# A change to a kernel

A Trainium2 kernel in raw Bass. Each change is traced through the code before it is run; then its result is given, and at the end why.

## The inputs

From the reference program:

~~~python
D_MODEL = 1024
BATCH = 1
SEQ = 1024
DEPTH = 1
DEC_BATCH = 8
DEC_SEQ = 1
PAST_LEN = 8192
PAGE_SIZE = 128
N_META = 16
MIX_WIDTH = D_MODEL
CONV_CH = MIX_WIDTH // 2
CONV_WIDTH = 3
RET_HEADS = 4
QK_DIM = (MIX_WIDTH // 2) // RET_HEADS
V_DIM = (MIX_WIDTH // 2) // RET_HEADS
RET_WIDTH = RET_HEADS * V_DIM
CHUNK = 128
D_FF = 4 * D_MODEL
ROPE_BASE = 10000.0
EPS = 1e-6
IN_WIDTHS = (CONV_CH, CONV_CH, CONV_CH, RET_HEADS * QK_DIM, RET_HEADS * QK_DIM, RET_WIDTH, RET_WIDTH)
IN_TOTAL = sum(IN_WIDTHS)
SPLITS = tuple(int(s) for s in np.cumsum(IN_WIDTHS)[:-1])
kernel_name = "hymba_conv_retention_decode_step"
_drawn_inputs = setup_inputs
def setup_inputs(seed: int = 0) -> dict:
    key = jax.random.key(seed)
    ks = jax.random.split(key, 16)
    f32 = jnp.float32
    return {
        "x_prompt": jax.random.normal(ks[0], (BATCH, SEQ, D_MODEL), f32),
        "x_sample": jax.random.normal(ks[1], (DEC_BATCH, DEC_SEQ, D_MODEL), f32),
        "cache_conv": jax.random.normal(ks[2], (DEPTH, DEC_BATCH, CONV_WIDTH - 1, CONV_CH), f32),
        "state_ret": 0.5 * jax.random.normal(ks[3], (DEPTH, DEC_BATCH, RET_HEADS, QK_DIM, V_DIM), f32),
        "meta_tokens": jax.random.normal(ks[4], (N_META, D_MODEL), f32),
        "norm_mix": 1.0 + 0.02 * jax.random.normal(ks[5], (DEPTH, D_MODEL), f32),
        "w_in": jax.random.normal(ks[6], (DEPTH, D_MODEL, IN_TOTAL), f32) * D_MODEL ** -0.5,
        "conv_w": jax.random.normal(ks[7], (DEPTH, CONV_WIDTH, CONV_CH), f32) * CONV_WIDTH ** -0.5,
        "w_out": jax.random.normal(ks[8], (DEPTH, MIX_WIDTH, D_MODEL), f32) * MIX_WIDTH ** -0.5,
        "norm_mlp": 1.0 + 0.02 * jax.random.normal(ks[9], (DEPTH, D_MODEL), f32),
        "w_up": jax.random.normal(ks[10], (DEPTH, D_MODEL, D_FF), f32) * D_MODEL ** -0.5,
        "w_down": jax.random.normal(ks[11], (DEPTH, D_FF, D_MODEL), f32) * D_FF ** -0.5,
        "norm_final": 1.0 + 0.02 * jax.random.normal(ks[12], (D_MODEL,), f32),
    }
def setup_inputs(seed=0):
    import zlib
    import numpy as np
    out = dict(_drawn_inputs(seed))
    spreads = {}
    factors = {'norm_mlp': 3.573, 'norm_final': 2.859}
    for name, (base, spread) in spreads.items():
        noise = np.random.default_rng([zlib.crc32(name.encode()), seed]).standard_normal(out[name].shape)
        drawn = base * np.exp(spread * noise) if base else spread * noise
        out[name] = __import__('jax').numpy.asarray(drawn.astype(out[name].dtype))
    for name, factor in factors.items():
        out[name] = (out[name] * factor).astype(out[name].dtype)
    return out
~~~

## The kernel

This version passes the check below. Parts that the changes do not touch are left out, as marked.

~~~python
from contextlib import ExitStack
import concourse.bass as bass
import numpy as np
from concourse import mybir
from concourse.alu_op_type import AluOpType as ALU
F32 = mybir.dt.float32
F32R = mybir.dt.float32r
ACT = mybir.ActivationFunctionType
P = 128
D = 1024
META = 16
SEQ = 1024
SAMPLES = 8
# ... lines 14 to 18 left out
KT = D // P
PROMPT = META + SEQ
COLS = PROMPT + SAMPLES
XT = -(-COLS // P)
LAST = COLS - (XT - 1) * P
CHUNKS = XT - 1
SQ = 32
# ... lines 26 to 29 left out
CH = D // 2
# ... lines 31 to 41 left out
HALF = (COLS - META) // 2
TQ = HALF // 2
SEQ_OUT = [(n, l) for n in range(KT) for l in ((0, 1) if n < 4 else (1, 0))]
GROUPS = len(SEQ_OUT)
# ... lines 46 to 48 left out
BANK = (0, 1, 0, 1, 2, 1, 2)
STARTS = (True, True, False, False, True, False, False)
# ... lines 51 to 68 left out
    c0 = META + HALF * half
# ... lines 70 to 82 left out
AHEAD = {}
for _wi in range(5, NW):
    for _i in range(7):
        AHEAD.setdefault(max((3300 + 650 * (_wi - 5) + 55 * _i) // 100, 7 * (_wi - 2) + _i), []).append((_wi, _i))
# ... lines 87 to 93 stand in the diff
EARLY_F, LATE_F = (0, 1, 2, 4, 5, 6), (3, 7)
Y_FREE = {4: 1, 5: 1, 6: 1, 7: 1, 8: 3}
SUM_T, A_T, B_T, C_T, D_T = (7, 10), 8, 11, 12, 13
def dn_cols(ts):
# ... lines 98 to 108 left out
def program(nc, io):
    ctx = ExitStack()
    with ctx:
# ... lines 112 to 119 left out
        def sem(name):
            return ctx.enter_context(nc.semaphore(name))
# ... lines 122 to 140 left out
        OP = 4 * 4 * HALF
# ... lines 142 to 166 left out
        S = at("S", [P], F32, region(512))
# ... lines 168 to 172 left out
        ones = at("ones", [P], F32, region(512))
# ... lines 174 to 188 left out
        o_smp, sq_smp, std_smp, r_smp = (at(n, [SAMPLES], F32, smp + 32 * i) for i, n in enumerate(("o_smp", "sq_smp", "std_smp", "r_smp")))
# ... lines 190 to 207 left out
        up_s = [at(f"up_s{i}", [512], F32, p) for i, p in enumerate((S_NEXT, o2 + 12288, O_END, o2 + 12288 + 2176))]
# ... lines 209 to 223 left out
        FREE = [mid_place(0, j, lo) for j in range(7) for lo in range(2)]
# ... lines 225 to 236 left out
        sq_sum = at("sq_sum", [2, LW], F32, w + OP + 4096)
        sq_last = at("sq_last", [4, LW], F32, FREE[8])
# ... lines 239 to 244 left out
        def late_rows(n, first):
            (r0, l0), (r1, l1) = ACC[n][first], ACC[n][first + 1]
            o0, o1 = (COLS * r + META + HALF * l + EDGE[1] for r, l in ((r0, l0), (r1, l1)))
# ... lines 248 to 251 left out
        def acc(n, which):
            row, half = ACC[n][which]
# ... lines 254 to 262 left out
        pair = [ctx.enter_context(nc.psum_tensor(f"pair{i}", [P, 2, 512], F32)) for i in range(4)]
        bank = [pair[i // 2][:, i % 2, :] for i in range(8)]
        MAIN = bank[0:3]
        O_B, SC_B, KT_B, S_B, SMP_B = bank[3:8]
        XT_B = [(bank[3], bank[4]), (bank[5], bank[6])]
# ... lines 268 to 273 left out
        y_stored = [sem(f"y_stored{i}") for i in range(4)]
# ... lines 275 to 279 left out
        w_gained, w_high, w_ready = sem("w_gained"), sem("w_high"), sem("w_ready")
        main_done, main_read = sem("main_done"), sem("main_read")
        rot_added, q_ready, u_ready, gate_ready = sem("rot_added"), sem("q_ready"), sem("u_ready"), sem("gate_ready")
        conv_done = sem("conv_done")
# ... lines 284 to 290 stand in the diff
        yhi_done, ylo_done = sem("yhi_done"), sem("ylo_done")
        ctail_done, ctailT_done, crows_ready = sem("ctail_done"), sem("ctailT_done"), sem("crows_ready")
        xs_done, h_done, hsq_done, ssq_done = sem("xs_done"), sem("h_done"), sem("hsq_done"), sem("ssq_done")
        sum_done, std2_done, r_moved, rstd2_done = sem("sum_done"), sem("std2_done"), sem("r_moved"), sem("rstd2_done")
# ... lines 295 to 301 left out
        c22_saved, c21_saved = [sem(f"c22_saved{i}") for i in range(2)], [sem(f"c21_saved{i}") for i in range(2)]
        dn_in, dn_sums, dn_high, dn_ready = [sem("dn_in0"), sem("dn_in1")], sem("dn_sums"), sem("dn_high"), sem("dn_ready")
        dn_done, dn_read, a1_copied = sem("dn_done"), sem("dn_read"), sem("a1_copied")
        mid_in, mid_high, mid_ready = [sem(f"mid_in{j}") for j in range(7)], sem("mid_high"), sem("mid_ready")
# ... lines 306 to 312 stand in the diff
        def wait_alone(engine, semaphore, value):
            engine.wait_ge(semaphore, value)
            engine.sem_inc(passed, 1)
        w_in_t = io["w_in"][0].rearrange("(k p) n -> p k n", p=P)
        w_out_t = io["w_out"][0].rearrange("(k p) n -> p k n", p=P)
        w_up_t = io["w_up"][0].rearrange("(k p) n -> p k n", p=P)
        w_down_t = io["w_down"][0].rearrange("(k p) n -> p k n", p=P)
        xp, xs, meta = io["x_prompt"][0], io["x_sample"], io["meta_tokens"]
# ... lines 321 to 330 left out
        SUM_B = bank[1]
# ... lines 332 to 338 left out
        def _(sp):
# ... lines 340 to 345 left out
            def load_x(i):
# ... lines 347 to 351 left out
                if i == 0:
                    sp.dma_start(x_raw[:, s, 0:CH], xp[0:P, 0:CH]).then_inc(x_half, 16)
                    sp.dma_start(ident[:, :], io["ident"]).then_inc(ident_in, 16)
# ... lines 355 to 368 left out
            sp.dma_start(prm_raw[GMLP:GMLP + KT, :], io["norm_mlp"].rearrange("l (k p) -> (l k) p", p=P)).then_inc(prm_in, 16)
            sp.dma_start(prm_raw[CW:CW + 12, :], io["conv_w"].rearrange("l r (c p) -> (l r c) p", p=P)).then_inc(prm_in, 16)
            sp.dma_start(prm_raw[CACHE:PROWS, :], io["cache_conv"].rearrange("l b r (c p) -> (l b r c) p", p=P)).then_inc(prm_in, 16)
# ... lines 372 to 379 left out
            sp.dma_start(cosr[:, :], io["cos_t"]).then_inc(tab_in, 16)
            sp.dma_start(sinr[:, :], io["sin_t"]).then_inc(tab_in, 16)
            sp.dma_start(mask[:, :, :], io["mask_t"]).then_inc(tab_in, 16)
            sp.dma_start(dec[:, :, :], io["dec_t"]).then_inc(tab_in, 16)
            sp.dma_start(hsc[:, :, :], io["hsc_t"]).then_inc(tab_in, 16)
            sp.dma_start(io["new_conv_sample"][0, :, 0, :], io["cache_conv"][0, :, 1, :]).then_inc(conv_out, 16)
# ... lines 386 to 455 left out
            def store_row(q, j):
                which = (0, 6, 2).index(j)
                sp.wait_ge(mid_set, 4 * q + which + 1)
                sp.dma_start(m_dram[q, :, j, :], hid_half(j, 0)).then_inc((first_saved, c22_saved, c21_saved)[which][q % 2], 16)
# ... lines 460 to 485 left out
            def load_h(n, i):
                which = (1, 0, 3, 2)[i]
                f, l = n + 4 * (which // 2), which % 2
# ... lines 489 to 540 left out
            sp.dma_start(gain_f[:, :], io["norm_final"].unsqueeze(0).to_broadcast([P, D])).then_inc(norm_in, 16)
            for i, (l, c0, c1) in enumerate(FINAL):
# ... lines 543 to 545 left out
                r0 = HALF * (l or 0) + c0
                if l is None:
                    for half in range(2):
                        r0 = HALF * half + c0
                        sp.dma_start(io["y_prompt"][0, r0:r0 + n, :], y[n * half:n * half + n, :]).then_inc(y_stored[i % 4], 16)
                elif i == FIRST_LATE:
                    for part in range(2):
                        sp.wait_ge(f_ready, FIRST_LATE + part + 1)
                        sp.dma_start(io["y_prompt"][0, r0:r0 + n, CH * part:CH * part + CH], y[0:n, CH * part:CH * part + CH]).then_inc(y_stored[i % 4], 16)
                elif i == len(FINAL) - 1:
                    sp.wait_ge(f_ready, FIRST_LATE + 5)
                    sp.dma_start(io["y_prompt"][0, r0:r0 + n, 0:CH], y[0:n, 0:CH]).then_inc(y_stored[i % 4], 16)
                else:
# ... lines 559 to 568 stand in the diff
            sp.wait_ge(S_out, 16 * HEADS + 16)
        @block.gpsimd
        def _(pool):
            g = nc.gpsimd
            def gain(slot, loaded, gtile, ktiles=KT, k0=0):
# ... lines 574 to 576 left out
                g.tensor_tensor(wt, wt, gb, ALU.mult).then_inc(w_gained, 1)
# ... lines 578 to 586 left out
            def head(h, last):
                for n in range(INUNITS):
# ... lines 589 to 592 left out
                    if n < 2:
                        for t in range(NT):
# ... lines 595 to 598 left out
                            g.tensor_tensor(dst[:, a0:a1], rot1[:, s, 0:a1 - a0], rot2[:, s, 0:a1 - a0], ALU.add).then_inc(rot_added, 1)
# ... lines 600 to 616 left out
            def residual(n):
                g.tensor_tensor(hid[:, n, META:COLS], x_hi[:, n, META:COLS], x_lo[:, n, META:COLS], ALU.add).then_inc(xs_done, 1)
            def up_sum(u, i):
# ... lines 620 to 632 left out
                if i == 0:
                    g.tensor_tensor(sums[0][:, :], a21, a22, ALU.add).then_inc(up_sums, 1)
# ... lines 635 to 655 left out
            def down_sum(wi):
# ... lines 657 to 664 left out
                g.tensor_tensor(dn_s[0][:, :, :], a21, a22, ALU.add).then_inc(dn_sums, 1)
# ... lines 666 to 679 left out
            def close(q):
                b, n, ts = DN[q]
                c0, c1 = dn_cols(ts)
                for which, seen in ((2, 1), (1, 2), (3, 5)):
                    if which == 3 and q >= NW:
                        add_squares(q - NW)
                    pool.wait_ge(dn_read, 7 * q + (seen if q >= NW else 7))
                    c = acc(n, which)[:, c0:c1]
                    g.tensor_tensor(c, c, a1[:, n, c0:c1], ALU.add).then_inc(closed, 1)
                if q == ND - 1:
                    add_last()
            def add_squares(n):
                for pair_ in ((1,) if n == 0 else (0, 1)):
                    m = 2 * n + pair_
                    pool.wait_ge(hsq_done, GROUPS + m + 1)
                    if m > 1:
                        pool.wait_ge(ssq_done, GROUPS - 2 + m - 1)
                    g.tensor_tensor(sq_sum[:, :, :], sq_sum[:, :, :], sq_part[(m + 1) % 2][:, :, :], ALU.add).then_inc(ssq_done, 1)
            def add_last():
                pool.wait_ge(hsq_done, GROUPS + 7)
                pool.wait_ge(ssq_done, GROUPS - 2 + 5)
                g.tensor_tensor(sq_sum[:, 0, :], sq_sum[:, 0, :], sq_last[:, 0, :], ALU.add).then_inc(ssq_done, 1)
            def gather(n):
                for which in range(4):
                    l = which % 2
                    g.tensor_copy(rest_f[:, n + 4 * (which // 2), 4 * l:4 * l + 4], acc(n, which)[:, 2 * P:EDGE[1]]).then_inc(gathered, 1)
# ... lines 706 to 711 left out
            pool.wait_ge(d_half, 1)
            g.tensor_tensor(y_out[0][:, CH:D], y_out[0][:, CH:D], gain_f[:, CH:D], ALU.mult).then_inc(d_half, 1)
        @block.scalar
        def _(act):
            s = nc.scalar
            def high(slot, dst_slot, used, dst=w_hi):
                if used is not None:
                    act.wait_ge(main_done, used)
                s.activation(dst[:, dst_slot, :], w_raw[:, slot, :], ACT.Copy).then_inc(w_high, 1)
            act.dma_start(prm_raw[GMIX:GMIX + KT, :], io["norm_mix"].rearrange("l (k p) -> (l k) p", p=P)).then_inc(norm_in, 16)
            act.sem_inc(state_out, 16)
            act.sem_inc(S_out, 16)
            def x_high(i, halves=(0, 1)):
# ... lines 725 to 729 left out
                for hf in halves:
                    act.wait_ge(xT_done, 2 * min(i, BLK[0]) + hf + 1)
                    src = XT_B[i % 2][hf][:, :].rearrange("p (k c) -> p k c", c=P)[:, :, 0:rows_of(i)]
                    if i == XT - 1:
                        s.activation(x_end[:, 4 * hf:4 * hf + 4, 0:LAST], src, ACT.Copy)
                        s.activation(x_end[:, 4 * hf:4 * hf + 4, LAST:32], src[:, :, 0:32 - LAST], ACT.Copy)
                        for c0, c1, r0 in ENDS:
                            ins = s.activation(x_hi[:, 4 * hf:4 * hf + 4, c0:c1], src[:, :, r0:r0 + c1 - c0], ACT.Copy)
                    else:
                        ins = s.activation(x_hi[:, 4 * hf:4 * hf + 4, c0:c1], src, ACT.Copy)
                    ins.then_inc(xhi_done, 1)
            for i in range(XT):
# ... lines 742 to 759 left out
                act.wait_ge(x_in[i % 3], 16 * (i // 3 + 1) + 16 * (i == XT - 1))
                s.activation(q_dec[0:rows, 0:D], x_raw[0:rows, i % 3, :], ACT.Square, accum_out=ssq_x[0:rows, i:i + 1]).then_inc(ssqx_done, 1)
                act.wait_ge(ssqx_done, i + 1)
# ... lines 763 to 768 stand in the diff
            act.wait_ge(prm_ready, 3)
# ... lines 770 to 777 stand in the diff
            act.dma_start(io["v_smp"], v[META:LAST, XT - 1, :]).then_inc(vs_out, 16)
            def retention(h, step):
                if step > 0:
                    c = step - 1
# ... lines 782 to 795 left out
            def y_high(parts, l):
                c0, c1 = cols(l)
                for k0, k1 in parts:
                    ins = s.activation(y_hi[:, k0:k1, l, :], y_raw[:, k0:k1, c0:c1], ACT.Copy)
                ins.then_inc(yhi_done, 1)
            def head(h, last):
                for n in range(INUNITS):
                    if n + 1 < INUNITS or not last:
                        act.wait_ge(w_gained, INUNITS * h + n + 2)
                    else:
                        act.wait_ge(raw_in[0], 16 * (LOADS_OUT[0] + 1))
                    high((n + 1) % 3 if n + 1 < INUNITS else 0, (n + 1) % 2, G_HEAD * h + (G_IN + NT * n))
                    for t in range(NT):
# ... lines 809 to 821 left out
                        if j == 11:
                            act.wait_ge(state_new, h + 1)
                            act.dma_start(io["new_ret_sample"][0, :, bass.ds(h, 1), :, :].rearrange("b h d e -> d (b h) e"), state[:, :, :]).then_inc(state_out, 16)
                        if j == 12:
                            s.activation(std_o[:, 0:CHUNKS], ms_o[:, 0:CHUNKS], ACT.Sqrt, scale=1.0 / DK, bias=eps).then_inc(std_ready, 1)
                            act.wait_ge(S_ready, 9 * h + 9)
                            act.dma_start(io["new_ret_prompt"][0, 0, bass.ds(h, 1), :, :].rearrange("h d e -> (h d) e"), S[:, :]).then_inc(S_out, 16)
# ... lines 829 to 840 left out
                if last:
                    for l in range(2):
                        y_high(Y_PARTS[0], l)
                        if l == 0:
                            act.wait_ge(y_ready, 2 * h + 4)
# ... lines 846 to 854 left out
            act.dma_start(io["new_conv_prompt"][0, 0, :, :], c_rows[0:2, :]).then_inc(conv_out, 16)
            act.dma_start(io["new_conv_sample"][0, :, 1, :], c_rows[2:2 + SAMPLES, :]).then_inc(conv_out, 16)
            def square(gi):
# ... lines 858 to 861 left out
                if gi > 2:
                    act.wait_ge(ssq_done, gi - 2)
                s.activation(ssq_h[:, l, :] if n == 0 else h_sq[:, :], hid_half(n, l), ACT.Square).then_inc(hsq_done, 1)
# ... lines 865 to 886 left out
            def std_rows(t):
                act.wait_ge(sum_done, t + 1)
                if t == 1:
                    act.wait_ge(ssq_done, GROUPS - 2)
                for l in range(2):
                    ins = s.activation(std_row[t][0:1, l, :], pair[3][SQ * l:SQ * l + 1, l, 0:TQ], ACT.Sqrt, scale=1.0 / D, bias=eps[SQ * l:SQ * l + 1, :])
                ins.then_inc(std2_done, 1)
# ... lines 894 to 908 left out
            for gi in range(GROUPS):
                n, l = SEQ_OUT[gi]
                if gi % 2 == 0 and n + 1 < KT:
                    act.wait_ge(raw_in[(n + 1) % 2], 16 * (LOADS_OUT[(n + 1) % 2] + (n + 1) // 2 + 1))
                    high((n + 1) % 2, (n + 1) % 2, G_OUT + 3 * n)
# ... lines 914 to 925 left out
            def down_split(wi, i):
                n = dn_slot(wi)
                if wi == 0:
                    act.wait_ge(up_done, 7 * LASTU + i // 2 + 1)
                elif wi < 5:
                    act.wait_ge(dn_done, 7 * (wi - 1) + i + 1)
                elif wi == 5:
                    act.wait_ge(dn_read, 7 * 4)
                elif n < 2:
                    act.wait_ge(dn_done, 7 * (wi - 2) + i + 1)
                else:
                    act.wait_ge(dn_done, 7 * (NW - 4))
                if i in (0, 2, 5):
                    act.wait_ge(dn_in[wi % 2], 64 * (wi // 2 + 1))
                    src = dn_raw[wi % 2][:, 2 * A_OP[i][0] + A_OP[i][1], :, :]
                else:
                    act.wait_ge(dn_sums, 4 * wi + A_OP[i] + 1)
                    src = dn_s[A_OP[i]][:, :, :]
                s.activation(dn_hi[n][i][:, :, :], src, ACT.Copy).then_inc(dn_high, 1)
# ... lines 945 to 949 left out
            def squared(q, which):
                act.wait_ge(up_scaled, 4 * q + which + 1)
                x = (hid_half(0, 0), hid_half(6, 0), hid_half(2, 0), hid_half(3, 1))[which]
# ... lines 953 to 957 left out
            for q in range(UNITS):
                for i in range(7):
# ... lines 960 to 978 left out
                        s.activation(hid_half(0, 0).rearrange("p (t c) -> p t c", c=TQ), pair[0][:, :, 0:TQ], ACT.Copy).then_inc(x_copied, 1)
                    if q and i == 2:
                        squared(q, 0)
                    if q < LASTU:
# ... lines 983 to 991 stand in the diff
                        squared(0, 0)
                        squared(0, 1)
                    if q == 0 and i < 2:
# ... lines 995 to 998 left out
            for q, (b, n, ts) in enumerate(DN):
                for i in range(7):
# ... lines 1001 to 1007 left out
                    if q < 4:
                        down_split(q + 1, i)
                    else:
                        for wi, j in AHEAD.get(7 * q + i, ()):
                            down_split(wi, j)
                    if q == 0 and i == 6:
                        squared(LASTU, 3)
            def piece_squares(n):
                act.wait_ge(closed, 3 if n == 0 else 12 + 3 * n)
                act.wait_ge(dn_read, 7 * (NW - 3 if n == 0 else NW + n))
                for half in range(2):
                    m = 2 * n + half
                    if m > 2:
                        act.wait_ge(ssq_done, GROUPS - 2 + m - 2)
                    to = sq_part[(m + 1) % 2] if m else sq_sum
                    for src, rows in late_rows(n, 2 * half):
                        ins = s.activation(to[:, rows, :], src, ACT.Square)
                    ins.then_inc(hsq_done, 1)
            def last_square(at_):
                which = LAST_ORDER[at_]
                if which:
                    act.wait_ge(closed, 18 + (2, 1, 3).index(which) + 1)
                act.wait_ge(dn_read, 7 * (ND - 1) + LAST_READ[at_])
                s.activation(sq_last[:, which, :], acc(3, which)[:, EDGE[1]:EDGE[2]], ACT.Square).then_inc(hsq_done, 1)
            def late_std(j):
                act.wait_ge(fT_done, SUM_T[j])
                s.activation(std_l[:, 2 * j:2 * j + 2], SUM_B[:, 2 * j:2 * j + 2], ACT.Sqrt, scale=1.0 / D, bias=eps).then_inc(fstd_done, 1)
            piece_squares(0)
            for i in range(REST + 1):
# ... lines 1037 to 1040 left out
                    piece_squares(2)
                act.wait_ge(fT_done, i + 1)
                s.activation(sq_f[0:rows, :, :], final_bank(i)[0:rows, :, :], ACT.Square, accum_out=ssq_f[0:rows, i % 2:i % 2 + 1]).then_inc(fsq_done, 1)
                act.wait_ge(fsq_done, i + 1)
# ... lines 1045 to 1054 stand in the diff
            act.wait_ge(frstd_done, FIRST_LATE + 2)
            act.wait_ge(fT_done, D_T)
            act.wait_ge(y_stored[0], 16 * Y_FREE[END])
            s.activation(y_out[0][:, CH:D], final_bank(END)[:, 1, :], ACT.Copy, scale=rstd_l[:, 3:4]).then_inc(d_half, 1)
            act.wait_ge(d_half, 2)
            act.dma_start(io["y_prompt"][0, HALF * l + c0:HALF * l + c1, CH:D], y_out[0][0:c1 - c0, CH:D]).then_inc(y_stored[0], 16)
        @block.vector
        def _(dve):
# ... lines 1063 to 1066 left out
            dve.sem_inc(y_ready, 2)
            d.memset(eps, EPS).then_inc(const_set, 1)
            d.memset(ones[:, :], 1.0).then_inc(const_set, 1)
            d.memset(rstd_x[:, XT - 1:XT], 0.0).then_inc(const_set, 1)
            def read_v(i):
# ... lines 1072 to 1075 left out
                if i == XT - 1:
                    d.tensor_copy(vt[0:rows, :], MAIN[i % 3][32:32 + rows, :]).then_inc(pack_ready, 1)
                    dve.wait_ge(pack_ready, 3)
                    d.tensor_tensor(vt[0:rows, :], src, vt[0:rows, :], ALU.add).then_inc(pack_ready, 1)
# ... lines 1080 to 1089 left out
            for g in range(4):
# ... lines 1091 to 1095 left out
                else:
                    d.tensor_tensor(fold, fold, rows, ALU.add)
                    d.tensor_tensor(pick, pick, some, ALU.add).then_inc(const_set, 1)
                dve.wait_ge(const_set, 4 + g)
            def x_low(i, halves=(0, 1)):
# ... lines 1101 to 1105 left out
                for hf in halves:
                    dve.wait_ge(xhi_done, 2 * i + hf + 1)
                    src = XT_B[i % 2][hf][:, :].rearrange("p (k c) -> p k c", c=P)[:, :, 0:rows_of(i)]
                    if i == XT - 1:
                        d.tensor_tensor(x_end[:, 4 * hf:4 * hf + 4, 32:32 + LAST], src, x_end[:, 4 * hf:4 * hf + 4, 0:LAST], ALU.subtract).then_inc(pack_ready, 1)
                        for c0, c1, r0 in ENDS:
                            ins = d.tensor_tensor(x_lo[:, 4 * hf:4 * hf + 4, c0:c1], src[:, :, r0:r0 + c1 - c0], x_hi[:, 4 * hf:4 * hf + 4, c0:c1], ALU.subtract)
                    else:
                        ins = d.tensor_tensor(x_lo[:, 4 * hf:4 * hf + 4, c0:c1], src, x_hi[:, 4 * hf:4 * hf + 4, c0:c1], ALU.subtract)
                    ins.then_inc(xlo_done, 1)
# ... lines 1116 to 1143 left out
            def retention(h, step):
# ... lines 1145 to 1148 left out
                elif step > 0:
                    dve.wait_ge(Sinc_done, 9 * h + step + 1)
                    dve.wait_ge(S_ready, 9 * h + step)
                    d.scalar_tensor_tensor(out=S[:, :], in0=S[:, :], scalar=hsc[:, bass.ds(h, 1), GAMP:GAMP + 1].rearrange("p a b -> p (a b)"),
                                           in1=S_B[:, 0:P], op0=ALU.mult, op1=ALU.add).then_inc(S_ready, 1)
# ... lines 1154 to 1464 left out
            def final_norm(i, part=None):
                rows, j = final_rows(i), i % 2
                if part in (None, 0, 2):
                    dve.wait_ge(fstd_done, i + 1)
# ... lines 1469 to 1472 left out
                    if i >= 4:
                        dve.wait_ge(y_stored[i % 4], 16 * Y_FREE[i])
# ... lines 1475 to 1478 left out
                elif part < 2:
                    f0, f1 = CH * part, CH * part + CH
                    ins = d.scalar_tensor_tensor(out=y_out[i % 4][0:rows, f0:f1], in0=final_bank(i)[0:rows, part, :], scalar=rstd_f[0:rows, j:j + 1],
                                                 in1=gain_f[0:rows, f0:f1], op0=ALU.mult, op1=ALU.mult)
                    if part or i == len(FINAL) - 1:
                        ins.then_inc(f_ready, 1)
            def late_norm(i, turned_, part=None):
                dve.wait_ge(fT_done, turned_)
                if part != 1:
                    dve.wait_ge(y_stored[i % 4], 16 * Y_FREE[i])
                h0, h1 = (0, 2) if part is None else (part, part + 1)
                j = i - FIRST_LATE
# ... lines 1491 to 1493 left out
            def late_rstd(j):
                dve.wait_ge(fstd_done, FIRST_LATE + j + 1)
                d.reciprocal(rstd_l[:, 2 * j:2 * j + 2], std_l[:, 2 * j:2 * j + 2]).then_inc(frstd_done, 1)
                dve.wait_ge(frstd_done, FIRST_LATE + j + 1)
            for q, (b, n, ts) in enumerate(DN):
# ... lines 1499 to 1501 left out
                for p, i in enumerate(SPREAD if len(ts) == 1 else IN_TURN):
# ... lines 1503 to 1523 left out
                    elif b == 0 and i in (1, 2, 3, 5):
                        k = (1, 2, 3, 5).index(i)
                        dve.wait_ge(h_back[k], 16 * n + 16)
                        d.tensor_tensor(to, src, split(h_in[:, k, :]), ALU.add).then_inc(dn_read, 1)
                    else:
# ... lines 1529 to 1534 left out
                        d.tensor_tensor(to, src, to, ALU.add).then_inc(dn_read, 1)
# ... lines 1536 to 1540 left out
                        mid_sum(LASTU, i)
                    if b < BLOCKS - 1:
                        for half in range(2):
                            if 7 * n + i - half in MID_LOW[b > 0]:
# ... lines 1545 to 1550 stand in the diff
            late_rstd(1)
            late_norm(FIRST_LATE + 1, B_T)
            late_norm(FIRST_LATE + 2, C_T)
            late_norm(FIRST_LATE + 3, D_T, 0)
        @block.tensor
        def _(pe):
            m_ = nc.tensor
            def three(out, pairs, waits=None, middle=None):
                for i, (sh, sl, mh, ml) in enumerate(pairs):
                    if waits and i in waits:
                        pe.wait_ge(*waits[i])
                    m_.matmul(out, sh, mh, start=i == 0, stop=False)
                    m_.matmul(out, sh, ml, start=False, stop=False)
                    ins = m_.matmul(out, sl, mh, start=False, stop=i == len(pairs) - 1)
                    if middle and i == len(pairs) // 2 - 1:
                        middle()
                return ins
            def transposes(i, ks=range(KT)):
# ... lines 1569 to 1573 left out
                for k in ks:
# ... lines 1575 to 1578 left out
                    ins = m_.transpose(XT_B[i % 2][k // 4][:, P * (k % 4):P * (k % 4) + rows], x_raw[0:rows, i % 3, P * k:P * k + P], ident[0:rows, 0:rows])
                    if k % 4 == 3:
                        ins.then_inc(xT_done, 1)
            def v_rows(i):
# ... lines 1583 to 1587 left out
                if i == XT - 1:
                    pe.wait_ge(pack_ready, 2)
                    for k in range(KT):
                        m_.matmul(MAIN[i % 3][0:56, :], x_end[:, k, :], wv_hi[:, k, :], start=k == 0, stop=False, skip_group_check=True)
                    for k in range(KT):
                        ins = m_.matmul(MAIN[i % 3][0:LAST, :], x_end[:, k, 0:LAST], wv_lo[:, k, :], start=False, stop=k == KT - 1, skip_group_check=True)
                    ins.then_inc(main_done, 1)
                    return
                out = MAIN[i % 3][:, :]
                if i == 0:
                    for k in range(KT):
                        if k == 1:
                            transposes(0, range(4, KT))
                        if k == KT - 2:
                            pe.wait_ge(prm_in, 48)
                            m_.transpose(SMP_B[:, 0:PROWS], prm_raw[0:PROWS, :], ident[0:PROWS, 0:PROWS]).then_inc(prm_t, 1)
# ... lines 1604 to 1606 left out
                        m_.matmul(out, x_hi[:, k, c0:c1], wv_hi[:, k, :], start=k == 0, stop=False)
                        m_.matmul(out, x_lo[:, k, c0:c1], wv_hi[:, k, :], start=False, stop=False)
                        if k:
                            pe.wait_ge(w_ready, k)
                            m_.matmul(out, x_hi[:, k - 1, c0:c1], wv_lo[:, k - 1, :], start=False, stop=False)
                    pe.wait_ge(w_ready, KT)
                else:
                    for k in range(KT):
                        m_.matmul(out, x_hi[:, k, c0:c1], wv_hi[:, k, :], start=k == 0, stop=False)
                        m_.matmul(out, x_lo[:, k, c0:c1], wv_hi[:, k, :], start=False, stop=False)
                        if k < KT - 1:
                            m_.matmul(out, x_hi[:, k, c0:c1], wv_lo[:, k, :], start=False, stop=False)
                m_.matmul(out, x_hi[:, KT - 1, c0:c1], wv_lo[:, KT - 1, :], start=False, stop=True).then_inc(main_done, 1)
            def keep_warm(n):
                for _ in range(n):
                    m_.matmul(MAIN[2][:, 0:P], ones[:, :], ones[:, :], start=True, stop=True)
# ... lines 1623 to 1627 left out
            m_.transpose(SMP_B[:, 0:KT], prm_raw[0:KT, :], ident[0:KT, 0:KT]).then_inc(prm_t, 1)
            keep_warm(WARM[1])
            for i in range(XT):
# ... lines 1631 to 1633 left out
                if i == XT - 2:
                    pe.wait_ge(rstdx_done, XT)
                    m_.transpose(SMP_B[0:XT, 0:P], rstd_x, ident[:, :]).then_inc(prm_t, 1)
# ... lines 1637 to 1639 left out
            def retention(h, step):
                if step == 0:
                    pe.wait_ge(ktok_ready, 2 * h + 1)
                    wait_alone(pe, vtail_ready, h + 1)
                    m_.matmul(S_B[:, 0:P], k_meta[:, :], v_tail[:, :], start=True, stop=True).then_inc(Sinc_done, 1)
# ... lines 1645 to 1663 left out
            def head(h, last):
                for n in range(INUNITS):
                    pe.wait_ge(w_ready, INUNITS * h + (U_IN + n + 1))
                    for t in range(NT):
# ... lines 1668 to 1674 left out
                        if j == 15:
                            def middle():
                                pe.wait_ge(smp_read, 2 * h + 1)
                                m_.matmul(SMP_B[:, SAMPLES:2 * SAMPLES], ones[:, :], sq_smp[:, :], start=True, stop=True).then_inc(smp_done, 1)
# ... lines 1679 to 1681 left out
                        if j == 12:
                            pe.wait_ge(state_new, h + 1)
                            pe.wait_ge(rot_added, 6 * h + 6)
                            for g in range(4):
                                ins = m_.matmul(KT_B[SQ * g:SQ * g + SQ, 0:2 * P], q_rot[:, COLS - SQ:COLS], state[:, 2 * g:2 * g + 2, :].rearrange("p b e -> p (b e)"), start=True, stop=True)
                            ins.then_inc(smp_done, 1)
                        if j == 14:
                            pe.wait_ge(masked, 9 * h + 9)
                            m_.matmul(SMP_B[:, 0:SAMPLES], o_ext[:, :], fold, start=True, stop=True).then_inc(smp_done, 1)
# ... lines 1691 to 1695 left out
            for h in range(HEADS):
                ins = m_.transpose(SMP_B[0:2 + SAMPLES, P * h:P * h + P], c_tail[:, h, :], ident[:, :])
            ins.then_inc(ctailT_done, 1)
            def out_tile(j):
# ... lines 1700 to 1706 left out
                elif j < 6:
                    pe.wait_ge(y_ready, 2 * HEADS + 2)
# ... lines 1709 to 1711 left out
                for idx, k in enumerate(K_ORDER):
# ... lines 1713 to 1716 left out
                    m_.matmul(to, sh, mh, start=idx == 0, stop=False)
                    m_.matmul(to, sh, ml, start=False, stop=False)
                    ins = m_.matmul(to, sl, mh, start=False, stop=idx == KT - 1)
                ins.then_inc(main_done, 1)
            def row_sums(t):
                pe.wait_ge(ssq_done, GROUPS - 2)
# ... lines 1723 to 1725 left out
                for l in range(2):
                    ins = m_.matmul(pair[3][SQ * l:SQ * l + SQ, l, 0:TQ], ones[:, 0:SQ], ssq_h[:, l, TQ * t:TQ * t + TQ], start=True, stop=True)
                ins.then_inc(sum_done, 1)
            for j in range(TILES):
                out_tile(j)
            def product(to, shs, sls, mhs, mls, i):
                last = len(mhs) - 1
                more = not STARTS[i]
                for k in range(len(mhs)):
                    m_.matmul(to, shs[k], mhs[k], start=STARTS[i] and k == 0, stop=False, skip_group_check=more)
                    m_.matmul(to, shs[k], mls[k], start=False, stop=False, skip_group_check=more)
                    ins = m_.matmul(to, sls[k], mhs[k], start=False, stop=k == last, skip_group_check=more)
                return ins
            for q in range(UNITS):
                for i in range(7):
# ... lines 1741 to 1762 left out
                    for t in range(2):
                        ins = product(pair[BANK[i]][:, t, 0:TQ], [up_hi[i][:, k, :] for k in range(4)], [up_lo[i][:, k, :] for k in range(4)],
                                      [b_hi[i][:, k, TQ * t:TQ * t + TQ] for k in range(4)], [b_lo[i][:, k, TQ * t:TQ * t + TQ] for k in range(4)], i)
                    ins.then_inc(up_done, 1)
# ... lines 1767 to 1779 stand in the diff
                if early:
                    pe.wait_ge(closed, 18)
                    pe.wait_ge(dn_read, 7 * (ND - 1))
                else:
                    pe.wait_ge(closed, 12 if i < FIRST_LATE else 21 if FINAL[i][0] else 19)
                if i in (2, 3, 4, 5):
                    pe.wait_ge(f_ready, i - 1)
                if i == FIRST_LATE and not early:
                    pe.wait_ge(dn_read, 7 * ND - 1)
                if i == FIRST_LATE + 1:
                    pe.wait_ge(dn_read, 7 * ND - 0)
                if i == FIRST_LATE + 2:
                    pe.wait_ge(dn_read, 7 * ND)
                    pe.wait_ge(fstd_done, FIRST_LATE + 2)
                if i == FIRST_LATE + 3:
# ... lines 1795 to 1797 left out
                for f in fs:
                    src = rest_f[:, f, :] if l is None else acc(f % 4, 2 * (f // 4) + l)[:, c0:c1]
                    ins = m_.transpose(final_bank(i)[0:final_rows(i), f // 4, P * (f % 4):P * (f % 4) + P], src, ident[:, :])
                ins.then_inc(fT_done, 1)
            for q, (b, n, ts) in enumerate(DN):
                wi = q if q < NW else q - 3
                for p, i in enumerate(SPREAD if len(ts) == 1 else IN_TURN):
# ... lines 1805 to 1830 left out
                    for t in ts:
                        c0, c1 = dn_cols(ts) if len(ts) == 1 else (TQ * t, TQ * t + TQ)
                        ins = product(half_bank(q, i)[:, 0:c1 - c0] if len(ts) == 1 else pair[BANK[i]][:, t, 0:TQ], [dn_hi[wn][i][:, k, :] for k in range(2)], [dn_lo[wn][i][:, k, :] for k in range(2)],
                                      [m_hi[b % 2][i][:, k, c0:c1] for k in range(2)], [m_lo[b % 2][i][:, k, c0:c1] for k in range(2)], i)
                    ins.then_inc(dn_done, 1)
                    if (q, p) in FINAL_AT:
                        final_transposes(FINAL_AT[(q, p)])
                    if (q, p) == EARLY_AT:
                        final_transposes(FIRST_LATE, EARLY_F, True)
            token_sums(0)
            final_transposes(FIRST_LATE, LATE_F)
            final_transposes(FIRST_LATE + 1, range(4))
            token_sums(1)
            final_transposes(FIRST_LATE + 1, range(4, KT))
            final_transposes(FIRST_LATE + 2)
            final_transposes(FIRST_LATE + 3)
def tables():
    f = np.float32
    inv = (f(1) / np.power(f(10000), np.arange(0, DK, 2, dtype=f) / f(DK))).astype(f)
    pos = np.concatenate([np.arange(PROMPT, dtype=f), np.full(SAMPLES, PAST, f)])
# ... lines 1851 to 1857 left out
    for h, g in enumerate(gamma):
# ... lines 1859 to 1874 left out
_OUTS = {
    "y_prompt": (1, SEQ, D),
# ... lines 1877 to 1882 left out
def kernel(**inputs):
# ... lines 1884 to 1886 left out
    arrays, io = {}, {}
# ... lines 1888 to 1891 left out
    for name, a in arrays.items():
        io[name[:-5]] = nc.dram_tensor(name, a.shape, mybir.dt.from_np(a.dtype), kind="ExternalInput").ap()
    for name, shape in _OUTS.items():
        io[name] = nc.dram_tensor(name + "_dram", shape, F32, kind="ExternalOutput").ap()
    io["v_smp"] = nc.dram_tensor("v_smp_dram", (SAMPLES, CH), F32, kind="Internal").ap()
# ... lines 1897 to 1899 left out
~~~

## The check

Each version is built for the chip and then run in the instruction-level simulator with its race detector on. The run must end, and the outputs must be finite and agree with the reference within bounds. A version can fail by a data race, a semaphore race, a deadlock, NaN or inf, wrong values, a read of memory that it has not written, or a refusal by the build. The simulator fills memory that was never written with NaN and refuses most reads of bytes that still belong to an earlier tile.

## Change 1, to the kernel above

~~~diff
--- before.py
+++ after.py
@@ -87,7 +87,7 @@
 EDGE = (0, 2 * P + 4, HALF)
 LATE_L = (1, 0)
 LAST_ORDER, LAST_READ = (0, 3, 1, 2), (4, 5, 6, 7)
-GROUP, GROUP_AT = ((3, 1), (2,)), (9, 10)
+LATE_ADDED = (2, 3)
 LW = EDGE[2] - EDGE[1]
 FINAL = [(l, c, c + P) for l in range(2) for c in (0, P)] + [(None, 2 * P, EDGE[1]), (1, EDGE[1], 388), (1, 388, HALF), (0, EDGE[1], 388), (0, 388, HALF)]
 REST, FIRST_LATE = 4, 5
@@ -284,7 +284,7 @@
         score_done, masked, ktok_ready = sem("score_done"), sem("masked"), sem("ktok_ready")
         turned = sem("turned")
         o_done, o_read, Sinc_done, S_ready = sem("o_done"), sem("o_read"), sem("Sinc_done"), sem("S_ready")
-        std_ready, o_normed, yT_done, y_ready = sem("std_ready"), sem("o_normed"), sem("yT_done"), sem("y_ready")
+        std_ready, o_normed, y_ready = sem("std_ready"), sem("o_normed"), sem("y_ready")
         ksmp_ready, state_dec, state_new = sem("ksmp_ready"), sem("state_dec"), sem("state_new")
         smp_done, smp_read = sem("smp_done"), sem("smp_read")
         silu_done, vtail_ready = sem("silu_done"), sem("vtail_ready")
@@ -306,7 +306,7 @@
         h_back, closed, gathered = [sem(f"h_back{i}") for i in range(4)], sem("closed"), sem("gathered")
         fT_done, fsq_done, fstd_done, frstd_done, f_ready = (sem(n) for n in (
             "fT_done", "fsq_done", "fstd_done", "frstd_done", "f_ready"))
-        d_half = sem("d_half")
+        d_half, late_added = sem("d_half"), sem("late_added")
         dve_own, passed = sem("dve_own"), sem("passed")
         def stores(passes, parity):
             return 16 * ((passes + 1 - parity) // 2)
@@ -559,10 +559,12 @@
                     if i > FIRST_LATE:
                         sp.wait_ge(f_ready, i + 2)
                     more = SAMPLES if l and c1 == HALF else 0
-                    sp.dma_start(io["y_prompt"][0, r0:r0 + n - more, :], y[0:n - more, :]).then_inc(y_stored[i % 4], 16)
+                    full = n - 2 * more
+                    sp.dma_start(io["y_prompt"][0, r0:r0 + full, :], y[0:full, :]).then_inc(y_stored[i % 4], 16)
                     if more:
+                        sp.dma_start(io["y_prompt"][0, r0 + full:r0 + n - more, :], y[full:n - more, :]).then_inc(y_stored[i % 4], 16)
                         sp.dma_start(io["y_sample"].rearrange("b s d -> (b s) d"), y[n - more:n, :]).then_inc(y_stored[i % 4], 16)
-            for i, count in enumerate((5, 3, 3, 2)):
+            for i, count in enumerate((5, 3, 4, 2)):
                 sp.wait_ge(y_stored[i], 16 * count)
             sp.wait_ge(conv_out, 48)
             sp.wait_ge(state_out, 16 * HEADS + 16)
@@ -763,6 +765,8 @@
                 if i == 0:
                     act.wait_ge(const_set, 2)
                 s.activation(std_x[0:rows, i:i + 1], ssq_x[0:rows, i:i + 1], ACT.Sqrt, scale=1.0 / D, bias=eps[0:rows, :]).then_inc(stdx_done, 1)
+            act.wait_ge(w_gained, 1)
+            high(0, 0, None)
             act.wait_ge(rstdx_done, XT)
             act.wait_ge(prm_t, 3)
             s.activation(r_rows[0:XT, :], SMP_B[0:XT, 0:P], ACT.Copy).then_inc(prm_ready, 1)
@@ -770,8 +774,6 @@
             act.dma_start(rx_dram[META:PROMPT].rearrange("(c p) -> c p", p=P), r_rows[0:CHUNKS, :]).then_inc(rx_moved, 16)
             for c0, c1, r0 in ENDS:
                 act.dma_start(rx_dram[c0:c1].unsqueeze(0), r_rows[CHUNKS:XT, r0:r0 + c1 - c0]).then_inc(rx_moved, 16)
-            act.wait_ge(w_gained, 1)
-            high(0, 0, None)
             act.wait_ge(rx_moved, 48)
             act.dma_start(rstd_b[:, :], rx_dram[0:COLS].unsqueeze(0).to_broadcast([P, COLS])).then_inc(rx_moved, 16)
             act.wait_ge(main_read, G_IN)
@@ -983,9 +985,13 @@
                         for u, j in SPLITS.get((q, i), ((q + 1, i),)):
                             up_split(u, j)
                     else:
+                        if i == 5:
+                            down_split(0, 5)
+                            down_split(0, 6)
                         for j in ((), (0,), (1,), (2,), (3,), (4, 5), ())[i]:
                             mid_split(j)
-                        down_split(0, i)
+                        if i < 5:
+                            down_split(0, i)
                     if q and i in (4, 5):
                         squared(q, i - 3)
                     if q == 0 and i == 6:
@@ -1045,10 +1051,9 @@
                 if i >= 2:
                     act.wait_ge(frstd_done, i - 1)
                 s.activation(std_f[0:rows, i % 2:i % 2 + 1], ssq_f[0:rows, i % 2:i % 2 + 1], ACT.Sqrt, scale=1.0 / D, bias=eps[0:rows, :]).then_inc(fstd_done, 1)
-            for i in range(3):
+            for i in range(4):
                 last_square(i)
             late_std(0)
-            last_square(3)
             late_std(1)
             END = len(FINAL) - 1
             l, c0, c1 = FINAL[END]
@@ -1545,6 +1550,14 @@
                                 mid_low(7 * (b + 1) + MID_LOW[b > 0][7 * n + i - half], half)
                     if (q, p) in NORM_AT:
                         final_norm(*NORM_AT[(q, p)])
+            for i in range(1, 4):
+                which = LAST_ORDER[i]
+                total = sq_sum[:, which % 2, :]
+                dve.wait_ge(hsq_done, GROUPS + 7 + i)
+                dve.wait_ge(ssq_done, GROUPS - 2 + 6)
+                if i > 1:
+                    dve.wait_ge(late_added, i - 1)
+                d.tensor_tensor(total, total, sq_last[:, which, :], ALU.add).then_inc(late_added, 1)
             late_rstd(0)
             late_norm(FIRST_LATE, A_T, 0)
             late_norm(FIRST_LATE, A_T, 1)
@@ -1767,13 +1780,12 @@
                     if q == 0 and i < 2:
                         row_sums(i)
             def token_sums(j):
-                pe.wait_ge(ssq_done, GROUPS - 2 + (6 if LATE_L[j] == 0 else 5))
-                pe.wait_ge(hsq_done, GROUPS + GROUP_AT[j])
+                pe.wait_ge(late_added, LATE_ADDED[j])
+                if j:
+                    pe.wait_ge(fstd_done, FIRST_LATE + 1)
                 for tile in range(2):
                     c0, c1 = (c - EDGE[1] for c in FINAL[FIRST_LATE + 2 * j + tile][1:])
-                    src = [sq_sum[:, LATE_L[j], c0:c1]] + [sq_last[:, which, c0:c1] for which in GROUP[j]]
-                    for k, sq in enumerate(src):
-                        ins = m_.matmul(SUM_B[:, 2 * j + tile:2 * j + tile + 1], sq, ones[:, 0:1], start=k == 0, stop=k == len(src) - 1)
+                    ins = m_.matmul(SUM_B[:, 2 * j + tile:2 * j + tile + 1], sq_sum[:, LATE_L[j], c0:c1], ones[:, 0:1], start=True, stop=True)
                 ins.then_inc(fT_done, 1)
             def final_transposes(i, fs=range(KT), early=False):
                 l, c0, c1 = FINAL[i]
~~~

### Trace

1. Hunks in order.
- H1: `GROUP, GROUP_AT` replaced by `LATE_ADDED = (2, 3)`.
- H2: semaphore `yT_done` removed.
- H3: semaphore `late_added` added.
- H4: the SP store of the tile holding the samples is split in two; final `y_stored[2]` count goes from 3 to 4.
- H5, H6: `act.wait_ge(w_gained, 1)` and `high(0, 0, None)` move ahead of the `r_rows` copy.
- H7: at q = LASTU, `down_split(0, 5)` and `down_split(0, 6)` are issued at i = 5 ahead of `mid_split`; touches `dn_hi`, `up_done`, `dn_in`, `dn_sums`, `dn_high`.
- H8: `last_square(3)` moves ahead of `late_std(0)`.
- H9: three VectorE adds of `sq_last` into `sq_sum`; `hsq_done`, `ssq_done`, `late_added`.
- H10: `token_sums` waits on `late_added` and `fstd_done`; one matmul per column of `SUM_B` (bank 1).

2. H1 to H3. The printed uses of `GROUP` and `GROUP_AT` lie in H10 and are removed. No printed line uses `yT_done`; left-out lines cannot be checked. One semaphore leaves and one arrives, so the total is unchanged.

3. H4 shapes. COLS = 1048, HALF = 516, EDGE = (0, 260, 516), LW = 256. FINAL[6] = (1, 388, 516) is the only tile with `more` = 8; n = 128. Then `full` = 112: rows 0:112, rows 112:120, and samples 120:128. DRAM rows r0 = 904 to 1016 and 1016 to 1024: disjoint, and together the old range. With `more` = 0, `full` = n.

4. H4 counts. Slot 2 takes i = 2 (one DMA) and i = 6 (now three): 4, matching `(5, 3, 4, 2)`. Slot 0: 1 + 2 + 1 + ScalarE's 1 = 5. Slot 1: 1 + 2 = 3. Slot 3: 2. Can the wait `16 * Y_FREE[6]` = 16 on `y_stored[2]` be met by the new DMA? The i = 6 stores follow `sp.wait_ge(f_ready, i + 2)`, raised by `late_norm(6)`, which itself follows that wait. Only the i = 2 store can supply the 16. The final wait is for the full 64.

5. H5, H6. Can `w_gained >= 1` depend on ScalarE work now behind it (`prm_ready` 3, the `rx_moved` DMAs)? `gain` needs the mix gains from the first `prm_t` transpose. The waits inside `gain` and its first call are left out. `high(0, 0, None)` writes `w_hi[:, 0, :]` with no `main_done` wait in either position; the waits it now precedes are `rstdx_done`, `prm_t` 3 and `prm_ready` 3. These order the `rstd_x` path; whether `w_hi` shares bytes with a buffer of the x phase is in left-out lines. The order of `w_high` increments is unchanged, since no other `high` lies between the two positions.

6. H7 order. `dn_high` increments stay in order 0 to 6. `down_split(0, 5)` waits `up_done >= 7*LASTU + 3`, and `down_split(0, 6)` waits `7*LASTU + 4`; these are its own waits and travel with it. They ask for products 2 and 3 of the last unit, below what i = 5 could otherwise need. Source of i = 5 is `dn_raw[0]` after `dn_in[0] >= 64`; source of i = 6 is `dn_s` after `dn_sums`.

7. H7 cycle. `down_split(0, 6)` now precedes `mid_split(4)` and `mid_split(5)`. Does GpSimd's `down_sum(0)` wait on those? Its waits and position are left out. `down_split(0, 1)`, `(0, 3)` and `(0, 4)` already take `dn_sums` counts of the same `down_sum(0)` before i = 5, so GpSimd is inside that routine by then. Lost ordering: the waits of `mid_split(4)` and `mid_split(5)` no longer precede the writes of `dn_hi[n][5]` and `dn_hi[n][6]`, nor do those of `squared(q, 2)` and whatever stands at the head of trip i = 6 precede the write of `dn_hi[n][6]`. The placement of `dn_hi` is left out; the printed guard is the `up_done` wait.

8. H8 cycle. `last_square(3)` has which = 2 and waits `closed >= 19` and `dn_read >= 7*ND`. `dn_read` comes from the DN loop, which TensorE and VectorE finish before `token_sums(0)` and `late_rstd(0)`; `closed` 19 comes from GpSimd's `close(ND - 1)`, which waits for `dn_read` counts of that loop. Nothing there needs `late_std(0)`, whose `fstd_done` count 6 is awaited only after the loop.

9. H9 counts. After GROUPS squares, `piece_squares` 0 to 2 give +6, so `last_square(0..3)` give GROUPS + 7, 8, 9, 10. This agrees with `add_last` waiting GROUPS + 7 for `sq_last[:, 0, :]`. Trips:
- i = 1: which 3, row 1, waits GROUPS + 8, the write of `sq_last[:, 3]`.
- i = 2: which 1, row 1, waits GROUPS + 9 and `late_added >= 1`.
- i = 3: which 2, row 0, waits GROUPS + 10 and `late_added >= 2`.
`add_squares` gives m = 1 to 5, five increments; `add_last` gives the sixth. `ssq_done >= GROUPS - 2 + 6` therefore puts every GpSimd write of `sq_sum` ahead of the first VectorE add. Same-engine read-after-write on row 1 is closed by the `late_added` wait. All operands are fp32 SBUF, shape [128, 256], full partitions.

10. H9 cycle. `add_last` ends `close(ND - 1)`, which waits `dn_read` counts raised in VectorE's loop, already done. ScalarE must pass the `for i in range(REST + 1)` loop, needing `fT_done` up to 5 and `frstd_done` up to 3. With EARLY giving count 6 and SUM_T[0] = 7, all five early transposes lie in the DN loop; they and EARLY's wait `f_ready` up to 4, so `final_norm(0..3)` lie in VectorE's loop as well. No wait points past H9.

11. H10 values. j = 0: LATE_L = 1, waits `late_added >= 2`: row 1 holds which 3 and 1, the old GROUP (3, 1). Columns 0:128 and 128:256. The third add writes row 0 only, disjoint. j = 1: row 0, waits 3: `add_last` plus which 2, the old GROUP (2,). The removed `ssq_done` and `hsq_done` waits are implied through H9. `fT_done` numbering is unchanged: 7, 8, 9, 10, 11, 12, 13.

12. H10 bank. The Trainium skill, "PSUM — Partial Sum Buffer", states that two engines on one bank and quadrant collide even at disjoint columns. `late_std(0)` reads bank 1 and raises `fstd_done` from 5 to 6. The old guard was `hsq_done` GROUPS + 10 behind `late_std(0)`; H8 removes it, and `pe.wait_ge(fstd_done, FIRST_LATE + 1)` = 6 replaces it. `late_std(0)` needs only `fT_done >= 7`. For `token_sums(0)`, earlier VectorE reads of bank 1 precede the adds that raise `late_added`. Each matmul has `start=True, stop=True`, which clears bits, not the neighbouring column's data.

13. Tail cycle. `token_sums(1)` follows transposes of tile 6, waiting `dn_read` 7*ND; `late_rstd(0)` waits `fstd_done` 6; `late_norm(5)` waits `fT_done` 8. Each is raised upstream.

14. Weighing. No printed line gives a fault. The riskiest new printed access is `token_sums(1)` writing bank 1, closed by `pe.wait_ge(fstd_done, FIRST_LATE + 1)`. Residual risk lies in the earlier writes of `dn_hi[n][6]` and `w_hi[:, 0, :]`, whose placements are left out: a possible race, less likely a deadlock. The forecast is a pass.

Verdict before the run: it passes the check (chance of passing: 77 in 100).

### Result

The version passed the check. It also gave the right result on a Trainium2 chip.

## Why change 1 passed

A near version failed with a data race:

~~~text
PsumBankConflict: PSUM bank conflict (core 0): Activation READ(pair0) and the earlier PE WRITE(pair0) both use PSUM bank 1, partitions 0-31, and nothing orders them: the earlier instruction is PE instruction #8145 and engine Activation is only synchronized with PE instructions through #8137.
Prior Instruction I-15682 :  PE Matmult out=[dt.float32@pair0_set+515:[[1024, 128], [1, 1]]] in=[dt.float32@ones_89_set:[[128, 128], [1, 1]], dt.float32@sq_sum_258_set+128:[[512, 128], [1, 128]]] start_tensor_calc=True stop_tensor_calc=True tile_size=(128, 128) tile_position=(0, 0)  update:S[fT_done]++1
[cut]
~~~

From that version to this one:

~~~diff
--- before.py
+++ after.py
@@ -1782,4 +1782,6 @@
             def token_sums(j):
                 pe.wait_ge(late_added, LATE_ADDED[j])
+                if j:
+                    pe.wait_ge(fstd_done, FIRST_LATE + 1)
                 for tile in range(2):
                     c0, c1 = (c - EDGE[1] for c in FINAL[FIRST_LATE + 2 * j + tile][1:])
~~~

The weak place is PSUM bank 1, `SUM_B`. `late_std(0)` on ScalarE reads `SUM_B[:, 0:2]` while `token_sums(1)` on TensorE writes columns 2 and 3. The Trainium skill, "PSUM — Partial Sum Buffer", states that two engines on one bank and quadrant collide even at disjoint columns; the message agrees.

The kernel before the change was protected indirectly: `token_sums(1)` waited for `hsq_done` GROUPS + 10, raised by `last_square(3)`, which stood behind `late_std(0)` on ScalarE. The change moves `last_square(3)` ahead of `late_std(0)`, so `late_added >= 3` says nothing about that read. `pe.wait_ge(fstd_done, FIRST_LATE + 1)` restores the order: five counts come from the `REST + 1` loop, and the sixth is raised by `late_std(0)` itself.

The near version lacks only that wait. Its I-15682 writes `pair0_set+515`, 512 + 3: bank 1, column 3, from `sq_sum` offset 128, row 0, with `fT_done` incremented. That is j = 1, tile 1, the last matmul of `token_sums(1)`. The Activation read is cut from the message. It must be `late_std(0)`, the only ScalarE work that the added wait orders beyond what `late_added >= 3` already does; it waits only for `fT_done >= 7`; `late_std(1)` waits for 10, the count this matmul raises. The near version on a chip: not run; by the skill page a collision there gives an error or wrong reads.

The trace in hindsight. Step 12 decided it: it saw that moving `last_square(3)` removed the old guard on bank 1 and that the `fstd_done` wait for 6 replaces it, the line whose absence fails the near version. 

Steps 2, 5 and 7 rested on left-out lines: uses of `yT_done`, the waits in `gain` and `down_sum(0)`, the placement of `w_hi` and `dn_hi`. Step 10 inferred the position of the early transposes and of `final_norm(0..3)` from SUM_T and `f_ready`, without the left-out FINAL_AT and NORM_AT. The simulator pass settles these for the check: no refusal, deadlock or race. The chip run gave the right result.

To carry over. When a change reorders instructions on an engine, list the waits elsewhere that were ordered only through the moved instruction's increment, and check that each PSUM bank still has a wait between one engine's read and TensorE's next write, even at different columns.
